# A change to a kernel

A Trainium2 kernel in Tile. Each change is traced through the code before it is run; then its result is given, and at the end why.

## The inputs

From the reference program:

~~~python
D_MODEL = 2048
BATCH = 1
SEQ = 512
DEPTH = 1
N_META = 16
CONV_W = D_MODEL // 2
N_CONV_GROUPS = 16
CONV_K = 3
RWKV_W = D_MODEL // 2
HEAD_N = 64
N_RWKV_HEADS = RWKV_W // HEAD_N
DECAY_LORA = 96
AAA_LORA = 96
GATE_LORA = 256
D_FF = 5632
FFN_K = 3
RMS_EPS = 1e-6
GN_EPS = 64e-5
DECAY_SCALE = math.exp(-0.5)
CONV_COLS = 3 * CONV_W
RWKV_COLS = 3 * RWKV_W + DECAY_LORA + AAA_LORA + GATE_LORA
IN_COLS = CONV_COLS + RWKV_COLS
kernel_name = "hymba_conv_rwkv7_hybrid_layer"
_drawn_inputs = setup_inputs
def setup_inputs(seed: int = 0) -> dict:
    key = jax.random.key(seed)
    ks = jax.random.split(key, 24)
    f32 = jnp.float32
    nrm = lambda k, shape, s: jax.random.normal(k, shape, f32) * s
    d = D_MODEL
    return {
        "x": nrm(ks[0], (BATCH, SEQ, d), 1.0),
        "meta_tokens": nrm(ks[1], (N_META, d), 1.0),
        "g_pre_mix": 1.0 + nrm(ks[2], (d,), 0.05),
        "w_in": nrm(ks[3], (d, IN_COLS), d ** -0.5),
        "conv_w": nrm(ks[4], (CONV_K, CONV_W), CONV_K ** -0.5),
        "mu_rwkv": jax.random.uniform(ks[5], (RWKV_COLS,), f32, 0.1, 0.9),
        "w_decay_up": nrm(ks[6], (DECAY_LORA, RWKV_W), 0.1 * DECAY_LORA ** -0.5),
        "w0": nrm(ks[7], (RWKV_W,), 0.5) - 0.5,
        "a_up": nrm(ks[8], (AAA_LORA, RWKV_W), 0.1 * AAA_LORA ** -0.5),
        "a0": nrm(ks[9], (RWKV_W,), 0.1),
        "g_up": nrm(ks[10], (GATE_LORA, RWKV_W), GATE_LORA ** -0.5),
        "k_k": 0.85 + nrm(ks[11], (RWKV_W,), 0.05),
        "k_a": 1.0 + nrm(ks[12], (RWKV_W,), 0.05),
        "r_k": nrm(ks[13], (N_RWKV_HEADS, HEAD_N), 0.1),
        "ln_x_w": 1.0 + nrm(ks[14], (RWKV_W,), 0.05),
        "ln_x_b": nrm(ks[15], (RWKV_W,), 0.02),
        "w_out": nrm(ks[16], (CONV_W + RWKV_W, d), (CONV_W + RWKV_W) ** -0.5),
        "g_post_mix": 1.0 + nrm(ks[17], (d,), 0.05),
        "g_pre_ffn": 1.0 + nrm(ks[18], (d,), 0.05),
        "w_gate_up": nrm(ks[19], (d, 2 * D_FF), d ** -0.5),
        "conv_ffn": nrm(ks[20], (FFN_K, D_FF), FFN_K ** -0.5),
        "w_down": nrm(ks[21], (D_FF, d), D_FF ** -0.5),
        "g_post_ffn": 1.0 + nrm(ks[22], (d,), 0.05),
    }
def setup_inputs(seed=0):
    import zlib
    import numpy as np
    out = dict(_drawn_inputs(seed))
    spreads = {}
    factors = {'w_decay_up': 8.0,
     'a_up': 3.415,
     'a0': 2.672,
     'k_k': 8.0,
     'ln_x_w': 3.116,
     'ln_x_b': 7.673}
    for name, (base, spread) in spreads.items():
        noise = np.random.default_rng([zlib.crc32(name.encode()), seed]).standard_normal(out[name].shape)
        drawn = base * np.exp(spread * noise) if base else spread * noise
        out[name] = __import__('jax').numpy.asarray(drawn.astype(out[name].dtype))
    for name, factor in factors.items():
        out[name] = (out[name] * factor).astype(out[name].dtype)
    return out
~~~

## The kernel

This version passes the check below. Parts that the changes do not touch are left out, as marked.

~~~python
import heapq
import math
from contextlib import ExitStack, contextmanager
import numpy as np
import concourse.bass as bass
import concourse.tile as tile
from concourse import mybir
F32 = mybir.dt.float32
F32R = mybir.dt.float32r
AF = mybir.ActivationFunctionType
ALU = mybir.AluOpType
AX = mybir.AxisListType
# ... lines 13 to 15 left out
SEQ = 512
META = 16
L = SEQ + META
KT = D // 128
CW = 1024
NP = 8
C = 32
# ... lines 23 to 26 left out
FF = 5632
NF = FF // 128
GF = 4
NG = NF // GF
EPS = 1e-6
GN_EPS = 64e-5
DS = math.exp(-0.5)
COLS = {}
NCOL = 0
for _n, _w in (("g_pre", KT), ("mu", 28), ("w0", NP), ("a0", NP), ("k_k", NP), ("k_a", NP), ("r_k", NP),
               ("lnw", NP), ("lnb", NP), ("conv_w", 3 * NP), ("g_post", KT), ("g_ffn", KT),
               ("conv_ffn", 3 * NF), ("g_post_ffn", KT)):
    COLS[_n] = NCOL
    NCOL += _w
T_WD, T_AD, T_GD, T_K, T_R, T_V, T_CC, T_CH, T_CB = 0, 1, 2, 4, 12, 20, 28, 36, 44
NT_IN = 52
KORD = (0, 1, 2, 3, 4, 5, 6, 8, 9, 10, 11, 12, 13, 14, 15, 7)
HW = 258
HA = 264
D1, D2, D3, F3 = 1.4, 1.5, 2.75, 0.85
NS, NSE, NDE, ND, SD = 3.0, 3.42, 8.0, 8.15, 13.0
PD1, PD2, PD3 = 4.69, 14.27, 1.82
LD, L1, L2, PO, FC = 4.5, 3.2, 3.0, 7.0, 0.68
I1, I2, I3, I4, I5, MD = 2.0, 3.5, 4.0, (29.0, 34.0, 34.0, 34.0), 5.0, 0.75
LAG, LATE = 7, 6
# ... lines 52 to 62 stand in the diff
TRIES = 8
LAND, GAP = 1.2, {"PE": 0.3, "DVE": 0, "ACT": 0, "POOL": 0, "SP": 0}
RANK = dict.fromkeys(("scan", "load", "inv", "ahead", "last", "prep", "lora", "norm", "lorain", "rkv", "conv"), 2)
class Tile:
    def __init__(self, pool, shape, dtype, kw):
        self.pool, self.shape, self.dtype, self.kw = pool, shape, dtype, kw
        self.key = (pool, kw.get("tag", kw.get("name")))
        self.bufs = kw.get("bufs", pool.bufs)
        self.real = None
        self.uses = []
        if pool.space == "dram":
            self.ids = np.arange(shape[0])
        else:
            g = -(-shape[0] // 32)
            self.ids = np.arange(g * int(np.prod(shape[1:]))).reshape([g] + list(shape[1:]))
        self.size = self.ids.size
    def get(self):
        if self.real is None:
            self.real = self.pool.real.tile(self.shape, self.dtype, **self.kw)
        return self.real
class View:
    def __init__(self, tile, ops, parts, ids):
        self.tile, self.ops, self.parts, self.ids = tile, ops, parts, ids
    @property
    def shape(self):
# ... lines 88 to 90 left out
    def __getitem__(self, key):
# ... lines 92 to 96 left out
        else:
            a, b, _ = k[0].indices(parts)
            parts, ids = b - a, ids[(slice(a // 32, -(-b // 32)),) + k[1:]]
        return self.then("__getitem__", (key,), {}, parts, ids)
    def rearrange(self, pattern, **kw):
        if self.tile.pool.space == "dram":
            return self.then("rearrange", (pattern,), kw, self.parts, self.ids)
        sides = []
        for side in pattern.split("->"):
            out, group = [], None
            for w in side.replace("(", " ( ").replace(")", " ) ").split():
                if w == "(":
                    group = []
                elif w == ")":
                    out.append(group)
                    group = None
                elif group is None:
                    out.append([w])
                else:
                    group.append(w)
            sides.append(out)
        size = {}
        for n, group in zip(self.ids.shape, sides[0]):
            known = 1
            for w in group:
                if w in kw:
                    size[w] = kw[w]
                    known *= kw[w]
            for w in group:
                if w not in size:
                    size[w] = n // known
        names = [w for g in sides[0] for w in g]
        ids = self.ids.reshape([size[w] for w in names])
        ids = ids.transpose([names.index(w) for g in sides[1] for w in g])
        ids = ids.reshape([int(np.prod([size[w] for w in g])) for g in sides[1]])
        return self.then("rearrange", (pattern,), kw, self.parts, ids)
    def unsqueeze(self, d):
        return self.then("unsqueeze", (d,), {}, self.parts, np.expand_dims(self.ids, d))
    def to_broadcast(self, shape):
        ids = np.broadcast_to(self.ids, (len(self.ids),) + tuple(shape[1:]))
        return self.then("to_broadcast", (shape,), {}, self.parts, ids)
    def bitcast(self, dtype):
        return self.then("bitcast", (dtype,), {}, self.parts, self.ids)
    def get(self):
        x = self.tile.get()
        for name, args, kw in self.ops:
            x = getattr(x, name)(*args, **kw)
        return x
# ... lines 145 to 150 left out
class Pool:
    def __init__(self, plan, real, bufs, space="sbuf"):
        self.plan, self.real, self.bufs, self.space = plan, real, bufs, space
    def tile(self, shape, dtype, **kw):
        t = Tile(self, shape, dtype, kw)
        return View(t, (), shape[0], t.ids)
class Engine:
    def __init__(self, plan, name, real):
        self.plan, self.name, self.real = plan, name, real
    def __getattr__(self, op):
        def call(*args, **kw):
            if self.plan.on:
                return self.plan.keep(self, op, args, kw)
            real = [x.get() if isinstance(x, View) else x for x in args]
            return getattr(self.real, op)(*real, **{k: x.get() if isinstance(x, View) else x for k, x in kw.items()})
        return call
class Plan:
    def __init__(self, tc):
        self.tc, self.on, self.kept, self.stage, self.rank, self.pe_rank = tc, False, [], 0, 2, 2
        self.head = 0.0
    @contextmanager
    def step(self, rank, pe=None):
        old = self.rank, self.pe_rank
        self.stage += 1
        self.rank, self.pe_rank = rank, rank if pe is None else pe
        yield
        self.rank, self.pe_rank = old
    def keep(self, engine, op, args, kw):
# ... lines 179 to 184 left out
        for a, write in [(a, False) for a in ins] + [(a, True) for a in outs]:
            if isinstance(a, View):
                m = a.mask()
                for j, n, w in a.tile.uses:
                    if (w or write) and n & m and j != x["i"]:
                        x["deps"].add(j)
                a.tile.uses.append((x["i"], m, write))
        self.kept.append(x)
    def slots(self):
        rings, seen = {}, {}
        for x in self.kept:
            for a in [x["out"]] + x["ins"]:
                if isinstance(a, View) and a.tile not in seen and a.tile.pool.space != "dram":
                    seen[a.tile] = True
                    ring = rings.setdefault(a.tile.key, [])
                    if len(ring) < a.tile.bufs:
                        ring.append(a.tile)
# ... lines 202 to 210 left out
    def time(self, x):
# ... lines 212 to 230 left out
        if e == "ACT":
            t = 0.15 + 0.00087 * n if psum else 0.19 + 0.00084 * n
            return t + (0.09 if isinstance(x["kw"].get("scale"), View) or isinstance(x["kw"].get("bias"), View) else 0)
# ... lines 234 to 243 left out
        return 0.155 + 0.00104 * n + (0.06 if isinstance(x["kw"].get("scalar"), View) else 0)
# ... lines 245 to 247 left out
    def two(self, x):
        e = x["engine"].name
        if e == "POOL":
            return x["op"] == "tensor_tensor"
        big = [a for a in x["ins"] if len(a.shape) > 1 and int(np.prod(a.ids.shape)) > 64]
        return e == "DVE" and len(big) > 1 and all(a.tile.pool.space == "sbuf" for a in big)
# ... lines 254 to 261 left out
    def order(self):
        self.slots()
        units, of, last = [], {}, None
        for x in self.kept:
            pe = x["engine"].name == "PE"
            if pe and last and last[-1]["out"].tile is x["out"].tile and last[-1]["stage"] == x["stage"]:
                last.append(x)
                of[x["i"]] = of[last[0]["i"]]
                continue
            units.append([x])
# ... lines 272 to 274 left out
        self.units, self.after = units, [[] for _ in units]
        self.before = [{of[j] for x in xs for j in x["deps"]} - {u} for u, xs in enumerate(units)]
        for u, vs in enumerate(self.before):
            for v in vs:
                self.after[v].append(u)
        self.cost = [sum(self.time(x) for x in xs) for xs in units]
        self.engine = [xs[0]["engine"].name for xs in units]
        self.kind = [0 if e == "SP" else xs[0]["rank"] for e, xs in zip(self.engine, units)]
        first = self.paths()
        best = None
        for _ in range(TRIES):
            began, ends = self.run(list(zip(self.kind, first)))
# ... lines 287 to 295 left out
    def paths(self):
# ... lines 297 to 299 left out
        for u in seq:
            for v in self.after[u]:
                left[v] -= 1
                if not left[v]:
                    seq.append(v)
        fill = [u for u in range(n) if self.kind[u] == FILL]
        then = dict(zip(fill, fill[1:]))
        at = [0.0] * n
        for u in reversed(seq):
            at[u] = min([at[v] - self.lag(u, v) for v in self.after[u]], default=0.0) - self.cost[u]
# ... lines 310 to 312 left out
    def back(self, ends):
        left, ready = [len(a) for a in self.after], [0.0] * len(self.units)
# ... lines 315 to 334 left out
    def run(self, rank):
# ... lines 336 to 339 left out
        free["PE"] = self.head
# ... lines 341 to 346 left out
        for _ in units:
# ... lines 348 to 355 left out
            if e in ("DVE", "POOL") and self.two(x):
                end, two = busy["POOL" if e == "DVE" else "DVE"]
                if two and end > t:
                    aside = [u]
                    while e == "DVE" and go[e] and self.two(units[aside[-1]][0]):
                        aside.append(heapq.heappop(go[e])[1])
                    u = aside.pop() if not self.two(units[aside[-1]][0]) else aside.pop(0)
# ... lines 363 to 365 left out
                    if self.two(x):
# ... lines 367 to 372 left out
            if e == "ACT":
                k = self.TABLE.get(x["kw"].get("func"), 0)
# ... lines 375 to 381 left out
            free[e], busy[e] = start + d, (start + d, self.two(x))
            dma = x["op"] == "dma_start"
            if dma and e == "POOL":
                ring.append((self.land(x, start + d), n))
            end = ring[-1][0] if dma and e == "POOL" else self.land(x, start + d) if dma else start + d + (0.22 if e == "PE" else 0)
            for v in self.after[u]:
# ... lines 388 to 393 left out
    def give(self):
        self.on = False
        with self.tc.manual_schedule():
            for x in self.order():
                getattr(x["engine"], x["op"])(*x["args"], **x["kw"])
        for x in self.kept:
            for a in [x["out"]] + x["ins"]:
                if isinstance(a, View):
                    a.tile.uses = []
        self.kept = []
def hymba(tc, I, out, ysp=None):
    nc = tc.nc
    plan = Plan(tc)
    V, S, G, PE, SP = (Engine(plan, n, e) for n, e in (("DVE", nc.vector), ("ACT", nc.scalar), ("POOL", nc.gpsimd),
                                                       ("PE", nc.tensor), ("SP", nc.sync)))
    ctx = ExitStack()
    def pool(ctx, name, bufs, kind="sbuf"):
        kw = {} if kind == "sbuf" else {"space": PSUM if kind == "psum" else DRAM}
        return Pool(plan, ctx.enter_context(tc.tile_pool(name=name, bufs=bufs, **kw)), bufs, kind)
    cp, ap, wp = pool(ctx, "cp", 1), pool(ctx, "ap", 1), pool(ctx, "wp", 2)
    mp, dp = pool(ctx, "mp", 2, "psum"), pool(ctx, "dp", 1, "dram")
    plan.on = True
# ... lines 416 to 418 left out
    z0 = cp.tile([128, 1], F32, name="z0")
    V.memset(z0, 0.0)
    S.activation(out=z0, in_=z0, func=AF.Copy, scale=1.0)
# ... lines 422 to 427 left out
    def wload(src, into=None):
        raw = wp.tile([128, 2 * HW], F32, name="raw", bufs=3)[:, :512]
        hi, lo = into or (wp.tile([128, 512], F32R, name="whi", bufs=3), wp.tile([128, 512], F32R, name="wlo", bufs=3))
        with plan.step(0.5):
            SP.dma_start(raw, src)
            S.copy(hi, raw)
            V.tensor_tensor(out=lo, in0=raw, in1=hi.bitcast(F32), op=ALU.subtract)
        return hi, lo
    def gemm(src, mov, spans, first=None, into=None, kept=None, parts=1):
        for ku in range(KT // 4):
# ... lines 438 to 441 left out
            for k4 in range(4):
                k = ku * 4 + k4
                ws = slice(k4 * 128, k4 * 128 + 128)
# ... lines 445 to 454 left out
    def fill(g):
        g = iter(g)
        while True:
            with plan.step(2, FILL):
# ... lines 459 to 463 left out
    def split(x, hi, lo, scale=None):
        if scale is None:
            S.copy(hi, x)
            V.tensor_tensor(out=lo, in0=x, in1=hi.bitcast(F32), op=ALU.subtract)
        else:
            S.activation(out=hi, in_=x, func=AF.Copy, scale=scale)
            V.scalar_tensor_tensor(out=lo, in0=x, scalar=scale, in1=hi.bitcast(F32), op0=ALU.mult, op1=ALU.subtract)
    def a_tiles(k, n):
        hi = ap.tile([128, L], F32R, name=f"ahi{k}")
        lo = ap.tile([128, L], F32R, name=f"alo{k}")
        return hi[:, :n], lo[:, :n]
    def rsqrt_guess(m, r, q):
        S.activation(out=r, in_=m, func=AF.Abs_reciprocal_sqrt)
        S.activation(out=q, in_=r, func=AF.Square)
        V.tensor_tensor(out=q, in0=m, in1=q, op=ALU.mult)
    def rms(ss, r, m, q, psp, tag, pb=2, eps=None, o=None):
        n = r.shape[-1]
        ps = psp.tile([128, 512], F32, name="psn", tag=tag, bufs=pb)[:, :n]
        for i, x in enumerate(ss):
            PE.matmul(ps, ones.to_broadcast([128, 128]), x, start=(i == 0), stop=(i == len(ss) - 1))
        if eps is None:
            V.tensor_scalar(out=m, in0=ps, scalar1=1.0 / D, scalar2=EPS, op0=ALU.mult, op1=ALU.add)
        else:
            V.scalar_tensor_tensor(out=m, in0=ps, scalar=1.0 / D, in1=eps, op0=ALU.mult, op1=ALU.add)
        rsqrt_guess(m, r, q)
        V.tensor_scalar(out=q, in0=q, scalar1=-0.5, scalar2=1.5, op0=ALU.mult, op1=ALU.add)
        V.tensor_tensor(out=r if o is None else o, in0=r, in1=q, op=ALU.mult)
    HL = ((0, 264), (264, 528))
    HY = ((0, 258), (258, TY))
    with ExitStack() as ctx1:
        p1, aux, stp = pool(ctx1, "p1", 1), pool(ctx1, "aux", 2, "psum"), pool(ctx1, "st", 2, "psum")
        par[0] = p1.tile([128, NMIX], F32, name="parm")
        SP.dma_start(par[0][:, :KT], I["par"][:, :KT])
# ... lines 497 to 501 left out
        for i in range(3):
            t = p1.tile([128, 2, 2, 64], F32, name=f"SUV{i}")
            G.memset(t, 0.0)
            SUV.append(t)
        AT = p1.tile([128, NC, 2, 2, C], F32, name="AT")
        G.memset(AT, 0.0)
        xs = []
        ss = []
        for k in range(KT):
            xr = p1.tile([128, LP], F32, name="krv"[k % 3], bufs=2)[:, :L]
            SP.dma_start(xr, I["xT"][k])
            if k == 1:
                SP.dma_start(par[0][:, KT:], I["par"][:, KT:NMIX])
                V.tensor_scalar(out=omu[:, :28], in0=par[0][:, COLS["mu"]:COLS["mu"] + 28], scalar1=-1.0, scalar2=1.0,
                                op0=ALU.mult, op1=ALU.add)
                V.tensor_scalar(out=omu[:, 28:], in0=par[0][:, COLS["k_a"]:COLS["k_a"] + NP], scalar1=-1.0, scalar2=1.0,
                                op0=ALU.mult, op1=ALU.add)
            if k == 2:
                V.memset(ones, 1.0)
                SP.dma_start(cst, I["cst"][:, 256:])
                SP.dma_start(par[1], I["par"][:, NMIX:])
            if k == 0:
                first = wload(I["w_in"][0][0])
            hi, lo = a_tiles(k, L)
            split(xr, hi, lo, pc("g_pre", k))
            xs.append((hi, lo))
            sq = p1.tile([128, LP], F32, name=("sg", "al", "t1", "t2", "t3", "Pi")[k if k < 2 else 2 + k % 4])[:, :L]
            S.activation(out=sq, in_=xr, func=AF.Square)
            if k < 2:
                ss.append(sq)
            else:
                (G, V)[k % 2].tensor_tensor(out=ss[k % 2], in0=ss[k % 2], in1=sq, op=ALU.add)
        norm1 = []
        def inproj(t, halves, into=None):
            ps = mp.tile([128, 2, 512], F32, name="mps")
            yield from gemm(I["w_in"][t], xs, [(ps[:, i, :b - a], a, b) for i, (a, b) in enumerate(halves)],
                            first if t == 0 else None, into, None, 1 if t in (T_WD, T_AD) else PARTS)
            return ps
        def evac(ps, t0, o, halves):
            rstd = norm1[0]
            with plan.step(0.6):
                if halves[0][1] - halves[0][0] == halves[1][1] - halves[1][0]:
                    n = halves[0][1] - halves[0][0]
                    a = halves[0][0]
# ... lines 546 to 548 left out
                else:
                    for i, (a, b) in enumerate(halves):
                        V.tensor_tensor(out=o[:, a - t0:b - t0], in0=ps[:, i, :b - a], in1=rstd[:, a:b], op=ALU.mult)
        def shift(ps, mi, o):
# ... lines 553 to 555 left out
            G.memset(zm[:, 0:1], 0.0)
            S.activation(out=zm[:, 1:], in_=z, func=AF.Copy, scale=pc("mu", mi))
            V.scalar_tensor_tensor(out=o, in0=z, scalar=omu[:, mi:mi + 1], in1=zm[:, :L], op0=ALU.mult, op1=ALU.add)
# ... lines 559 to 562 left out
        SP.dma_start(blk, I["cst"][:, 128:256])
# ... lines 564 to 579 left out
        def lora_in(t):
            if t == T_WD:
                wad = p1.tile(xr_shape, F32R, name="XR", bufs=2).rearrange("r c a p h t -> r (c a p h t)")
                wd, ad = inproj(t, HL), inproj(T_AD, HL, [
                    (wad[:, 1024 * i:1024 * i + 512], wad[:, 1024 * i + 512:1024 * i + 1024]) for i in range(KT // 4)])
                for _ in range(KT):
                    next(wd)
# ... lines 587 to 593 left out
                ps0 = yield from wd
                rstd = p1.tile([128, L], F32, name="rstd")
                m, q = p1.tile([128, LP], F32, name="t1"), p1.tile([128, LP], F32, name="t2")
                for a, b in HL:
                    rms([x[:, a:b] for x in ss], rstd[:, a:b], m[:, a:b], q[:, a:b], aux, "aux")
                norm1.append(rstd)
# ... lines 600 to 615 left out
        def lora(P, n):
# ... lines 617 to 620 left out
            raw = []
            for k in range(m // 128):
                raw.append(p1.tile([128, 128], F32, name="lr", bufs=2))
                SP.dma_start(raw[k], I["lora"][P, :, 128 * (n + k):128 * (n + k) + 128])
            yield 0, L1
            for k, x in enumerate(raw):
# ... lines 627 to 629 left out
            for k in range(m // 128):
                x, ws = lox[n + k], slice(128 * k, 128 * k + 128)
# ... lines 632 to 644 left out
        def rkv(P):
            for nm, T in (("k", T_K), ("r", T_R), ("v", T_V)):
                o = p1.tile([128, LP], F32, name=nm, bufs=2)
                G.memset(o[:, L:], 0.0)
                yield from shifted(T + P, o[:, :L])
                st[nm, P] = o
        def prep(P):
# ... lines 652 to 658 left out
            G.memset(sg[:, L:], 0.0)
            SP.dma_start(sg[:, :L], lsp[P][0])
            al = p1.tile([128, LP], F32, name="al")
            G.memset(al[:, L:], 0.0)
            SP.dma_start(al[:, :L], lsp[P][1])
            cs = sg
            for a, b in ((0, 9 * C), (9 * C, LP)):
                V.tensor_tensor_scan(out=cs[:, a:b], data0=smask[:, :b - a], data1=sg[:, a:b], initial=0.0, op0=ALU.mult,
                                     op1=ALU.add)
# ... lines 668 to 785 left out
        def load(s):
            inverses(s, 0)
            yield 0, SD
        def inverse(s):
# ... lines 790 to 793 left out
            H = C // 2
            tb = p1.tile([128, 2 * C * C + C], F32, name="tb")[:NQ]
            bb, tt = tb[:, :C * C + C], tb[:, C * C:]
# ... lines 797 to 901 left out
        def head_norm(P, tags):
# ... lines 903 to 936 left out
            if not ahead:
                g = p1.tile([128, L], F32, name="lo")
                SP.dma_start(g, lsp[P][2])
                V.scalar_tensor_tensor(out=yc, in0=yc, scalar=pc("lnb", P), in1=g, op0=ALU.add, op1=ALU.mult)
                SP.dma_start(ysp[NP + P], yc[:, T0:])
            else:
                o = p1.tile([128, LP], F32, name="k", bufs=2)[:, T0:L]
                V.scalar_tensor_tensor(out=o, in0=yc[:, T0:], scalar=pc("lnb", P), in1=g[:, T0:], op0=ALU.add,
# ... lines 945 to 949 left out
        def conv(j):
# ... lines 951 to 954 left out
            G.tensor_tensor(out=zc, in0=zc, in1=zh, op=ALU.mult)
# ... lines 956 to 958 left out
            S.activation(out=u, in_=zc[:, 0:TY], func=AF.Copy, scale=pc("conv_w", j))
            for i in (1, 2):
                V.scalar_tensor_tensor(out=u, in0=zc[:, i:i + TY], scalar=pc("conv_w", i * NP + j), in1=u,
                                       op0=ALU.mult, op1=ALU.add)
            zb = p1.tile([128, TY], F32, name="z", bufs=2)
            evac(ps, T0, zb, HB)
            (G if j < NP - 1 else V).tensor_tensor(out=u, in0=u, in1=zb, op=ALU.mult)
# ... lines 966 to 971 left out
        def task(name, gen, after, rank):
            tasks.append([rank, name, gen, after, 0.0])
        loras = [("lora", i, n) for i in range(NP) for n in range(3)]
        for P in range(NP):
# ... lines 976 to 981 left out
            if p:
                task(("inv", s), inverse(s), [("prep", P)], 0)
                task(("ahead", s), ahead(s), [("prep", P)] + ([("scan", s - 1)] if s else loras), 0)
                task(("load", s), load(s), [("inv", s)] + ([("half", s - 1)] if s else []), 0)
                task(("scan", s), scan(s), [("ahead", s), ("load", s)] + ([("scan", s - 1)] + ([("norm", s - 2)] if s > 1 else []) if s else []), 0)
# ... lines 987 to 999 left out
        while tasks or any(fills) or cur:
# ... lines 1001 to 1004 left out
            if go:
# ... lines 1006 to 1011 left out
                try:
                    with plan.step(RANK[t[1][0]]):
# ... lines 1014 to 1032 left out
            try:
                with plan.step(RANK[cur[0][0]], FILL):
# ... lines 1035 to 1040 left out
        for i, k in enumerate(KORD):
# ... lines 1042 to 1046 left out
            yf.append(a_tiles(i, 2 * HA))
            ys.append([x[:, :TY] for x in yf[i]])
            split(yr, *ys[i])
        plan.give()
    with ExitStack() as ctx2:
        p2, ps2 = pool(ctx2, "p2", 1), pool(ctx2, "ps2", 1, "psum")
        WB = {"R": 5, "H": 3, "O": 3}
        h = p2.tile([128, KT, TY], F32, name="acc", bufs=1)
        hsp = dp.tile([KT + 1, 128, SEQ], F32, name="hsp")
        def two():
            return p2.tile([128, 2, 258], F32, name="q", bufs=3)
        def small(n=258):
            return two()[:, 0, :n]
        def wide(name="raw"):
            if name == "raw":
                return wp.tile([128, 2 * HW], F32, name="raw", bufs=3)
            return p2.tile([128, 2 * HW], F32, name=name, bufs=1)
        def big(tag, dtype=F32R):
            return p2.tile([128, 1024], dtype, name=tag, bufs=WB[tag])
        def rms2(ss, r, o=None):
            n = r.shape[-1]
            m = small(n)
            rms(ss, r, m, small(n), ps2, "d", o=o)
            return m
        def rms1(i):
            o = ps2.tile([128, 512], F32, name="r1p", tag="d", bufs=2)[:, :HY[i][1] - HY[i][0]]
            with plan.step(0):
                rms2([ss[i], sq[i]], r1[i], o)
            r1[i] = o
        def by_half(t):
            return [t[:, i * HW:i * HW + b - a] for i, (a, b) in enumerate(HY)]
        ss, r1 = by_half(wide("hxh")), by_half(wide("hxl"))
        hs = [a_tiles(m, 2 * HA) for m in range(KT)]
        WIN = ((0, 258), (256, TY))
        sq = [None, None]
        def mixed(x, m, i):
            a, b = HY[i]
            sq[i] = ss[i] if m == 0 else small(b - a)
            with plan.step(0 if m >= KT - 2 else 2):
                S.activation(out=sq[i], in_=x, func=AF.Square)
            if 0 < m < KT - 1:
                G.tensor_tensor(out=ss[i], in0=ss[i], in1=sq[i], op=ALU.add)
            S.activation(out=h[:, m, a:b], in_=x, func=AF.Copy, scale=pc("g_post", m))
        def residual(i):
            a, b = HY[i]
            c, d = WIN[i]
            for m in range(0, KT, 2):
                x, src = h[:, m:m + 2, a:b], I["xT"][m:m + 2, :, T0 + a:T0 + b]
                V.tensor_tensor(out=x, in0=x, in1=r1[i].unsqueeze(1).to_broadcast([128, 2, b - a]), op=ALU.mult)
                for n in range(2):
                    G.dma_start(x[:, n], src[n], accum_op=ALU.add)
                for n in (m, m + 1):
                    with plan.step(1):
                        split(h[:, n, c:d], *act(n, i), pc("g_ffn", n))
                if i:
                    SP.dma_start(hsp[m:m + 2].rearrange("m p t -> p m t"), h[:, m:m + 2, 2:])
# ... lines 1103 to 1110 left out
        H = KT // 2
        def block(n):
            return p2.tile([128, H, 2, 258], F32R, name=f"tt{n}", bufs=1)
        def plus(o, x, y):
            V.tensor_tensor(out=o, in0=x, in1=y, op=ALU.add)
        def less(o, x, y):
            V.tensor_tensor(out=o, in0=x, in1=y, op=ALU.subtract)
        def load(src):
            raw = big("R", F32)
            SP.dma_start(raw, src)
            return raw
        def parted(raw, hi=None, lo=None):
            hi, lo = hi or [big("H")], lo or [big("O")]
            n = 1024 // len(hi)
            for i, x in enumerate(hi):
                S.copy(x, raw[:, i * n:i * n + n])
            n = 1024 // len(lo)
            for i, x in enumerate(lo):
                hn = len(hi) * n // 1024
                hp = hi[0][:, i * n:i * n + n] if len(hi) == 1 else hi[i]
                V.tensor_tensor(out=x, in0=raw[:, i * n:i * n + n], in1=hp.bitcast(F32), op=ALU.subtract)
            def at(parts, c):
                n = 1024 // len(parts)
                return parts[c // n][:, c % n:c % n + 128]
            return lambda c: at(hi, c), lambda c: at(lo, c)
        T2, T3, T4 = (block(n) for n in range(3))
        def sums(j):
            y = [big(n, F32)[:, :TY] for n in ("RR" if j else "HO")]
            for x, k in zip(y, (j, H + j)):
                SP.dma_start(x, ysp[KORD[k]])
            t = two()
# ... lines 1142 to 1148 left out
        plan.head = HEAD
        for m in range(MS):
            plan.on = m >= MP
            for _ in range(JS[m]):
                sums(next(left))
            t = mp.tile([128, 2, 512], F32, name="mps")
            ps = [t[:, i] for i in range(2)]
            run(fill(gemm(I["w_out"][m], ys, [half(ps, i)[0] for i in range(2)])))
            for i in range(2):
                mixed(ps[i][:, :HY[i][1] - HY[i][0]], m, i)
            if m == 1:
                for x, o in zip(yf[:H], y12):
# ... lines 1161 to 1165 left out
        for j in range(H):
            y = again(j, wide()[:, :TY])
# ... lines 1168 to 1174 left out
        def product(raw, x, o=None, start=True):
            o = ps2.tile([128, 512], F32, name="u", bufs=2)[:, :258] if o is None else o
            w = parted(raw)
            for p, q in ((0, 0), (0, 1), (1, 0)):
                with plan.step(2, FILL):
# ... lines 1180 to 1183 left out
        def pair(n):
            a22, a21, a11, a12 = (load(I["w_pair"][n, i]) for i in (3, 2, 0, 1))
            s1 = big("R", F32)
            plus(s1, a21, a22)
            k = two()
# ... lines 1189 to 1196 left out
            c = product(a11, Y11, mp.tile([128, 2, 512], F32, name="mps")[:, 0, :258])
# ... lines 1198 to 1216 left out
        for n, m in enumerate(range(KT - 2, KT)):
            kw = p2.tile([128, KT // 4, 2, 512], F32R, name=f"tt{n}", bufs=1)
            keep = [(kw[:, ku, 0], kw[:, ku, 1]) for ku in range(KT // 4)]
            if n == 0:
                ps = [ps2.tile([128, 512], F32, name="u", bufs=2) for _ in range(2)]
            else:
                t = mp.tile([128, 2, 512], F32, name="mps")
                ps = [t[:, i] for i in range(2)]
            run(fill(gemm(I["w_out"][m - KT + 2 + MS], ys, half(ps, 0), into=keep)))
            mixed(half(ps, 0)[0][0], m, 0)
            last.append((ps, keep))
        for j in range(H):
            for x, o in zip(yf[j], y12[j]):
# ... lines 1230 to 1232 left out
        for m, (ps, keep) in zip(range(KT - 2, KT), last):
# ... lines 1234 to 1242 left out
        rb = wide("rb")
        rw = [rb[:, i * HW:i * HW + 258] for i in range(2)]
# ... lines 1245 to 1254 left out
        def chain(f, zg, up, i0=0, i1=2, s=None):
            s = {} if s is None else s
            z3 = zg.rearrange("p (i t) -> p i t", i=2)[:, i0:i1]
            r3 = rb.rearrange("p (i t) -> p i t", i=2)[:, i0:i1]
            w = slice(256 * i0, 256 * i1)
            def half3(x):
                return x[:, w].rearrange("p (i t) -> p i t", t=256)
            def c0():
                G.tensor_tensor(out=z3[:, :, :258], in0=z3[:, :, :258], in1=r3[:, :, :258], op=ALU.mult)
            def c1():
                if "u" not in s:
                    s["u"] = wide()
                S.activation(out=half3(s["u"]), in_=z3[:, :, 0:256], func=AF.Copy, scale=pc("conv_ffn", f))
            def c2():
                u3 = half3(s["u"])
                for i in (1, 2):
                    V.scalar_tensor_tensor(out=u3, in0=z3[:, :, i:i + 256], scalar=pc("conv_ffn", i * NF + f),
                                           in1=u3, op0=ALU.mult, op1=ALU.add)
# ... lines 1273 to 1281 left out
            def c4():
                if f not in hid:
                    if f % GF < 3:
                        hid[f] = [wp.tile([128, 512], F32R, name=n, bufs=3) for n in ("whi", "wlo")]
                    else:
                        hid[f] = [p2.tile([128, 2 * HW], F32R, name=n, bufs=1)[:, :SEQ] for n in ("hxh", "hxl")]
                split(s["u"][:, w], *[x[:, w] for x in hid[f]])
            return [c0, c1, c2, c3, c4]
        def plain(f, ps, pu):
            zg = wide()
            for i in range(2):
                S.copy(zg[:, i * HW:i * HW + 258], ps[i])
            return chain(f, zg, pu)
        def first(f, n):
            t = mp.tile([128, 2, 512], F32, name="mps")
            u = ps2.tile([128, 512], F32, name="u", bufs=2)
# ... lines 1298 to 1304 left out
        for b in range(4):
            def pair(n):
                return [wp.tile([128, 512], F32R, name=n, bufs=3) for _ in range(2)]
            w0.append(parted(load(I["w_gu"][0, b]), None if b < 3 else pair("whi"), None if b < 3 else pair("wlo")))
        for b in range(4):
            if b % 2 == 0:
                t = p2.tile([128, 2, 2, 1024], F32R, name=f"tt{b // 2}", bufs=1)
            w1.append(parted(load(I["w_gu"][1, b]), [t[:, b % 2, 0]], [t[:, b % 2, 1]]))
        def beside():
            yield from residual(1)
            sb = [wide() for _ in range(2)]
            for j in range(H):
                for n in (2 * j, 2 * j + 1):
                    x = sb[j % 2] if n < 4 and n % 2 == 0 else two().rearrange("p a b -> p (a b)")
                    S.activation(out=x[:, :TY], in_=h[:, n], func=AF.Square)
                    if x is not sb[j % 2]:
                        V.tensor_tensor(out=sb[j % 2][:, :TY], in0=sb[j % 2][:, :TY], in1=x[:, :TY], op=ALU.add)
                yield
            norms.append(sb)
        def normed(o, m, c):
            for i in range(o.shape[1]):
                S.activation(out=o[:, i], in_=h[:, m + i, c:c + 258], func=AF.Copy, scale=pc("g_ffn", m + i))
            return o
        def sums(X2, X3):
            for j in range(0, H, 2):
                x = normed(two(), j, 0)
                t = normed(wide().rearrange("p (a b) -> p a b", a=2), j, 256)
# ... lines 1332 to 1335 left out
                u = normed(two(), H + j, 256)
# ... lines 1337 to 1342 left out
        def last_sum(X2, j, n):
            x = normed(two()[:, :n], H + j, 0)
            t = wide().rearrange("p (a b) -> p a b", a=2)[:, :n]
            V.tensor_tensor(out=t, in0=X2[:, j:j + n, 0].bitcast(F32), in1=X2[:, j:j + n, 1].bitcast(F32), op=ALU.add)
# ... lines 1347 to 1364 left out
        for i, (c, d) in enumerate(HY):
            m2 = rms2([x[:, c:d] for x in sb], rb[:, i * HW + 2 * i:i * HW + 2 * i + d - c])
            SP.dma_start(hsp[KT, :, 256 * i:256 * i + 256], m2[:, 2 - 2 * i:])
        V.tensor_copy(rb[:, HW:HW + 2], rb[:, 256:258])
# ... lines 1369 to 1371 left out
        for f in (2, 3):
            t = mp.tile([128, 2, 512], F32, name="mps")
            ff.append(([t[:, i, :258] for i in range(2)],
                       [ps2.tile([128, 512], F32, name="du"[f - 2], bufs=2)[:, :256] for _ in range(2)]))
            n = 0
            for b in (0, 2, 1, 3):
                w = parted(load(I["w_gu"][f, b]))
# ... lines 1379 to 1390 left out
            chains.append(plain(f, *ff[f]))
# ... lines 1392 to 1394 left out
        acc = p2.tile([128, KT, SEQ], F32, name="acc", bufs=1)
# ... lines 1396 to 1402 left out
        ev = {}
        def at(k, fn, *a):
            ev.setdefault(k, []).append(lambda: fn(*a))
        def seven(f):
            b = len(units)
            s = {}
            def get(n, i):
                s[n] = load(I["w_gu"][f, i])
            def total(e, o, x, y, op):
                e.tensor_tensor(out=s[o], in0=s[x], in1=s[y], op=op)
            def s1():
                s["s1"] = big("R", F32)
                total(V, "s1", "a21", "a22", ALU.add)
            at(b - 6, get, "a22", 3)
            at(b - 5, get, "a21", 2)
            at(b - 4, get, "a11", 0)
            at(b - 2, s1)
            at(b - 2, get, "a12", 1)
            at(b - 1, total, V, "a11", "s1", "a11", ALU.subtract)
            at(b, total, G, "a21", "a22", "a11", ALU.subtract)
            at(b, total, V, "s1", "a12", "a11", ALU.subtract)
            def kept(n):
                def post(o):
                    s[n] = small()
                    S.copy(s[n], o)
                return post
            def p3(o):
                s["zg"] = wide()
                plus(s["zg"][:, HW:HW + 258], o, s["u2"])
            def p7(o):
                s["zu"] = wide()
# ... lines 1434 to 1438 left out
            def unit(raw, x, bank, post, go=False):
                u = {}
                def prep():
                    u["w"] = parted(s[raw])
                def pe():
                    if bank is None:
                        o = ps2.tile([128, 512], F32, name="u", bufs=2)[:, :258]
                    else:
                        if not go:
                            s["xy", bank] = mp.tile([128, 2, 512], F32, name="mps")
                        o = s["xy", bank][:, 0, :258]
# ... lines 1450 to 1457 left out
                units.append((prep, pe, lambda: post(u["o"])))
# ... lines 1459 to 1466 left out
            if f < NF - 1:
                def step(i):
                    if i == 0:
                        s["chain"] = chain(f, s["zg"], s["zu"])
                    s["chain"][i]()
                for i in range(5):
                    at(e - 1 + (i if i < 4 or f % GF else 9), step, i)
            else:
                two = {}
                def begin(i):
                    s["c", i] = chain(f, s["zg"], s["zu"], i, i + 1, two)
# ... lines 1478 to 1486 left out
                ev["rest"] = rest
        def down_pe(g, m, pd, w, a, b, ii):
            for i in ii:
                xs_ = hid[g * GF + i]
                for pi, (p, q) in enumerate(((0, 0), (0, 1), (1, 0))):
                    PE.matmul(pd, w[p](512 * (m % 2) + 128 * i), xs_[q][:, a:b], start=(i == 0 and pi == 0),
                              stop=(i == GF - 1 and pi == 2))
        def add_up(g, m, pd, a, b):
            if g == 0:
                S.copy(acc[:, m, a:b], pd)
            else:
                V.tensor_tensor(out=acc[:, m, a:b], in0=acc[:, m, a:b], in1=pd, op=ALU.add)
        def down(g, n):
            k = len(units)
            u = {}
            def get():
                u["raw"] = load(I["w_down"][g, n])
            at(k - 5, get)
            def prep():
                u["w"] = parted(u["raw"])
            def pe():
                u["o"] = [ps2.tile([128, 512], F32, name="ud"[n % 2], bufs=2) for _ in range(2)]
                for i in range(2):
                    down_pe(g, 2 * n + i, u["o"][i], u["w"], 0, SEQ, range(GF))
            def post():
                for i in range(2):
                    add_up(g, 2 * n + i, u["o"][i], 0, SEQ)
            units.append((prep, pe, post))
        for f in range(4, NF):
            seven(f)
            if f % GF == 0:
                for n in range(KT // 2):
                    down(f // GF - 1, n)
        for i, k in enumerate((0, 1, 2, 3, 4)):
            at(k, chains[3][i])
        for i, j in enumerate(range(J4, H)):
            at(1 + i, last_sum, T2, j, 1)
        for k in range(-6, K0):
            with plan.step(2, FILL):
                if k >= 0:
                    units[k][1]()
            with plan.step(2):
                if k > 0:
                    units[k - 1][2]()
                for e in ev.pop(k, []):
                    e()
                if 0 <= k + 2 < len(units):
                    units[k + 2][0]()
        plan.give()
        with tc.manual_schedule(engines={mybir.EngineType.PE}):
            with tc.manual_schedule(engines={mybir.EngineType.DVE, mybir.EngineType.Activation, mybir.EngineType.Pool}):
                for k in range(K0, len(units)):
                    units[k][1]()
                    units[k - 1][2]()
                    for e in ev.pop(k, []):
# ... lines 1542 to 1627 stand in the diff
    r = {}
    x = np.concatenate([A["meta_tokens"], A["x"][0]], axis=0)
    r["xT"] = x.T.reshape(KT, 128, L)
    def tiles(w):
        k, n = w.shape
        return w.reshape(k // 512, 4, 128, n // 128, 128).transpose(3, 0, 2, 1, 4).reshape(n // 128, k // 512, 128, 512)
    w = A["w_in"]
    o = 3 * CW
    def pad(a, n):
        return np.concatenate([a, np.zeros(a.shape[:-1] + (n - a.shape[-1],), a.dtype)], axis=-1)
    o3 = o + 3 * CW
    cols = [pad(w[:, o3:o3 + 96], 128), pad(w[:, o3 + 96:o3 + 192], 128), w[:, o3 + 192:o3 + 448],
            w[:, o + CW:o + 2 * CW], w[:, o:o + CW], w[:, o + 2 * CW:o + 3 * CW],
            w[:, CW:2 * CW], w[:, 2 * CW:3 * CW], w[:, :CW]]
    r["w_in"] = tiles(np.concatenate(cols, axis=1))
    w = A["w_out"].reshape(KT, 128, D)[list(KORD)].reshape(D, D)
    a, b = 128 * MS, D - 256
    r["w_out"] = tiles(np.concatenate([w[:, :a], w[:, b:]], axis=1))
    r["w_pair"] = w[:, a:b].reshape(2, KT // 2, 128, -1, 2, 128).transpose(3, 4, 0, 2, 1, 5).reshape(-1, 4, 128, 1024)
    r["w_gu"] = A["w_gate_up"].reshape(2, KT // 2, 128, 2, NF, 128).transpose(4, 3, 0, 2, 1, 5).reshape(NF, 4, 128, 1024)
    r["w_down"] = A["w_down"].reshape(NG, GF, 128, KT // 2, 2, 128).transpose(0, 3, 2, 4, 1, 5).reshape(
        NG, KT // 2, 128, 1024)
    def up(w):
        w = w.reshape(-1, NP, 128).transpose(1, 0, 2)
        return np.concatenate([w, np.zeros((NP, 128 - w.shape[1], 128), w.dtype)], axis=1)
# ... lines 1653 to 1674 left out
def kernel(**inputs):
# ... lines 1676 to 1680 left out
    I = {k: nc.dram_tensor(k + "_dram", v.shape, mybir.dt.from_np(v.dtype), kind="ExternalInput").ap()
         for k, v in arrays.items()}
    out = nc.dram_tensor("out_dram", (KT, 128, SEQ), F32, kind="ExternalOutput").ap()
    with tile.TileContext(nc, schedule_with_timeline_sim=True) as tc:
        hymba(tc, I, out)
    r = run_bass_kernel_spmd(nc, [{k + "_dram": v for k, v in arrays.items()}], core_ids=[0])
    got = np.asarray(r.results[0]["out_dram"])
    return np.ascontiguousarray(got.reshape(D, SEQ).T)[None]
~~~

## The check

Each version is built for the chip and then run in the instruction-level simulator with its race detector on. The run must end, and the outputs must be finite and agree with the reference within bounds. A version can fail by a data race, a semaphore race, a deadlock, NaN or inf, wrong values, a read of memory that it has not written, or a refusal by the build. The simulator fills memory that was never written with NaN and refuses most reads of bytes that still belong to an earlier tile. Tile gives a tile its slot at its first write; tiles of one tag take their slots in the order in which the code first writes them, while other ready work may be reordered; a deadlock over slots is found when the kernel is built.

## Change 1, to the kernel above

~~~diff
--- before.py
+++ after.py
@@ -52,11 +52,11 @@
 PARTS = 3
 N1, N2 = 9, 5
 J4 = 6
-N4 = 2
 K0 = 4
 MS = 6
 MP, JS, HEAD = 2, (0, 0, 3, 3, 2, 0), 8.0
-GSUMS = ((0, 4, 8), (0, 2, 4, 8, 10))
+GSUMS = ((0, 4, 8, 12), (0, 4, 8, 12))
+SPLIT, NSQ, HEAD3 = 128, (1, 2), 4.0
 HOP = {"PE": 0.6, "DVE": 0.4, "ACT": 0.4, "POOL": 0.4, "SP": 3.0}
 FILL = 9
 DGE = 2048
@@ -1542,86 +1542,80 @@
                         e()
                     if k + 2 < len(units):
                         units[k + 2][0]()
+        plan.on, plan.head = True, HEAD3
+        with plan.step(1):
             units[-1][2]()
             ev.pop("rest")()
-            assert not ev, ev
-            HS = SEQ // 2
-            wd = []
-            def last_w(n):
-                if n == len(wd):
-                    raw = load(I["w_down"][NG - 1, n])
-                    if n < 2:
-                        wd.append(parted(raw))
-                    else:
-                        two = [a_tiles(2 * n - 4 + i, SEQ) for i in range(2)]
-                        wd.append(parted(raw, *zip(*two)))
-                return wd[n]
-            def last_down(a, b, after):
-                def bank(m):
-                    return ps2.tile([128, 512], F32, name="ud"[m % 2], bufs=2)[:, :b - a]
-                early = {m: bank(m) for m in range(4 if a else 0)}
-                for m in early:
-                    down_pe(NG - 1, m, early[m], last_w(m // 2), a, b, range(GF - 1))
-                for m in range(KT):
-                    pd = early.get(m) or bank(m)
-                    down_pe(NG - 1, m, pd, last_w(m // 2), a, b, range(GF - 1 if m in early else 0, GF))
+        assert not ev, ev
+        LAST = (SPLIT, SEQ), (0, SPLIT)
+        wd = []
+        def last_w(n):
+            if n == len(wd):
+                raw = load(I["w_down"][NG - 1, n])
+                if n < 2:
+                    wd.append(parted(raw))
+                else:
+                    two = [a_tiles(2 * n - 4 + i, SEQ) for i in range(2)]
+                    wd.append(parted(raw, *zip(*two)))
+            return wd[n]
+        hh = [p2.tile([128, H, SEQ], F32, name=f"tt{n}", bufs=1) for n in range(2)]
+        m2 = p2.tile([128, SEQ], F32, name="tt2", bufs=1)
+        ss3 = [wide()[:, :b - a] for a, b in LAST]
+        s3 = [wide()[:, :b - a] for a, b in LAST[:1]]
+        s3.append(p2.tile([128, 2 * HW], F32, name="rb", bufs=1)[:, :SPLIT])
+        r3 = []
+        def some(n):
+            return two().rearrange("p a b -> p (a b)")[:, :n]
+        def last_part(i):
+            a, b = LAST[i]
+            def bank(m):
+                return ps2.tile([128, 512], F32, name="ud"[m % 2], bufs=2)[:, :b - a]
+            def down_some(m, o, ii):
+                for f in ii:
+                    with plan.step(2, FILL):
+                        down_pe(NG - 1, m, o, last_w(m // 2), a, b, (f,))
+            sqs = [ss3[i]]
+            early = {m: bank(m) for m in range(0 if i else 4)}
+            for m in early:
+                down_some(m, early[m], range(GF - 1))
+            for m in range(KT):
+                pd = early.get(m) or bank(m)
+                down_some(m, pd, range(GF - 1 if m in early else 0, GF))
+                with plan.step(0 if m >= KT - 3 else 2):
                     add_up(NG - 1, m, pd, a, b)
-                    after(m)
-            halves = (HS, SEQ), (0, HS)
-            hh = [p2.tile([128, H, SEQ], F32, name=f"tt{n}", bufs=1) for n in range(2)]
-            m2 = p2.tile([128, SEQ], F32, name="tt2", bufs=1)
-            s3_, r3_ = wide(), wide()
-            ss3, r3 = ([t[:, i * HW:i * HW + HS] for i in range(2)] for t in (s3_, r3_))
-            sqs = [None, None]
-            def square(i):
-                a, b = halves[i]
-                def f(m):
                     if i == 0 and m == 2:
-                        V.tensor_scalar(out=z0, in0=acc[:, 0, a:a + 1], scalar1=0.0, scalar2=1.0, op0=ALU.mult,
-                                        op1=ALU.add)
+                        V.tensor_scalar(out=z0, in0=acc[:, 0, a:a + 1], scalar1=0.0, scalar2=1.0, op0=ALU.mult, op1=ALU.add)
                         S.activation(out=z0, in_=z0, func=AF.Abs_reciprocal_sqrt)
-                    if m == 0:
-                        sqs[i] = [ss3[i]]
-                    x = ss3[i] if m == 0 else small(HS)
+                    x = ss3[i] if m == 0 else some(b - a)
                     S.activation(out=x, in_=acc[:, m, a:b], func=AF.Square)
-                    if 0 < m < KT - 1 - i:
+                    if 0 < m < KT - NSQ[i]:
                         G.tensor_tensor(out=ss3[i], in0=ss3[i], in1=x, op=ALU.add)
-                    if m >= KT - 1 - i:
-                        sqs[i].append(x)
+                    if m >= KT - NSQ[i]:
+                        sqs.append(x)
+                with plan.step(1):
                     S.activation(out=acc[:, m, a:b], in_=acc[:, m, a:b], func=AF.Copy, scale=pc("g_post_ffn", m))
-                return f
-            def finish(i, m, n):
-                a, b = halves[i]
-                o = acc[:, m:m + n, a:b]
-                V.tensor_tensor(out=o, in0=o, in1=r3[i].unsqueeze(1).to_broadcast([128, n, HS]), op=ALU.mult)
-                e = G if m in GSUMS[i] else V
-                e.tensor_tensor(out=o, in0=o, in1=hh[m // H][:, m % H:m % H + n, a:b], op=ALU.add)
-            def store(i, m, n):
-                a, b = halves[i]
-                SP.dma_start(out[m:m + n, :, a:b].rearrange("m p t -> p m t"), acc[:, m:m + n, a:b])
-            def rms3(i):
-                n = HS
-                rms(sqs[i], r3[i], small(n), small(n), ps2, "u", eps=m2[:, slice(*halves[i])])
-            last_down(*halves[0], square(0))
-            for m in range(0, KT, 4):
-                SP.dma_start(hh[m // H][:, m % H:m % H + 4], hsp[m:m + 4].rearrange("m p t -> p m t"))
-            SP.dma_start(m2, hsp[KT])
-            S.activation(out=m2, in_=m2, func=AF.Copy, scale=EPS)
-            with tc.manual_schedule(engines={mybir.EngineType.DVE}):
-                second = square(1)
-                def after(m):
-                    second(m)
-                    if m == N4:
-                        rms3(0)
-                    if N4 < m <= N4 + 8:
-                        finish(0, 2 * (m - N4 - 1), 2)
-                        if (m - N4) % 2 == 0:
-                            store(0, 2 * (m - N4 - 2), 4)
-                last_down(*halves[1], after)
-                rms3(1)
+            o = mp.tile([128, 2, 512], F32, name="mps")[:, 0, :b - a]
+            with plan.step(0):
+                rms(sqs, s3[i], some(b - a), some(b - a), ps2, "u", eps=m2[:, a:b], o=o)
+            r3.append(o)
+        def finish(i, m, n):
+            a, b = LAST[i]
+            o = acc[:, m:m + n, a:b]
+            V.tensor_tensor(out=o, in0=o, in1=r3[i].unsqueeze(1).to_broadcast([128, n, b - a]), op=ALU.mult)
+            e = G if m in GSUMS[i] else V
+            e.tensor_tensor(out=o, in0=o, in1=hh[m // H][:, m % H:m % H + n, a:b], op=ALU.add)
+            SP.dma_start(out[m:m + n, :, a:b].rearrange("m p t -> p m t"), o)
+        last_part(0)
+        for m in range(0, KT, 4):
+            SP.dma_start(hh[m // H][:, m % H:m % H + 4], hsp[m:m + 4].rearrange("m p t -> p m t"))
+        SP.dma_start(m2, hsp[KT])
+        S.activation(out=m2, in_=m2, func=AF.Copy, scale=EPS)
+        last_part(1)
+        for i in range(2):
+            with plan.step(1):
                 for m in range(0, KT, 2):
-                    finish(1, m, 2)
-                    store(1, m, 2)
+                    finish(i, m, 2)
+        plan.give()
     ctx.close()
 def layout(np, inp):
     A = {k: np.asarray(v) for k, v in inp.items()}
~~~

### Trace

1. The diff, hunk by hunk.
- Constants: `N4` is removed, `GSUMS` changes, and `SPLIT, NSQ, HEAD3 = 128, (1, 2), 4.0` are added.
- The last unit's post and `ev.pop("rest")()` move out of the manual blocks into a kept plan with `plan.on = True`.
- `LAST = (SPLIT, SEQ), (0, SPLIT)`: the parts are columns 128..512 and 0..128, in place of two halves of 256.
- `hh` (tags tt0, tt1) and `m2` (tag tt2) keep their shapes. `ss3` takes two `raw` tiles, `s3` one `raw` tile and one `rb` tile.
- `last_part(i)` joins the down products, squares and scaling, and now also runs `rms(...)` with output in an `mps` PSUM tile.
- The loads of `hh` and `m2`, and the scaling of `m2` by EPS, stand after `last_part(0)`.
- `finish` now stores also; both parts finish after `last_part(1)`, then `plan.give()` emits everything.

2. Columns and shapes. Part 0 has b - a = 384 and part 1 has 128. `some(384)` slices a `q` tile of 2 * 258 = 516 elements, `wide()` has 2 * HW = 516, and a bank has 512. Each fits. The two spans cover 0..512 once, and `finish` runs m = 0, 2, ..., 14 with n = 2, so all 16 row blocks are stored. Closed.

3. Accumulation groups. In part 0, `early` holds m = 0..3 in tags u, d, u, d with `bufs=2`, so four separate slots. `down_some(m, early[m], range(GF - 1))` issues f = 0, 1, 2, and later range(3, 4) issues f = 3. In `down_pe` the start flag is `i == 0 and pi == 0` and the stop flag is `i == GF - 1 and pi == 2`, so splitting into `(f,)` calls leaves one start and one stop per group. The four open groups lie in different banks. The Trainium skill's PSUM page warns of a second `first_mm` clearing an open group only in the same bank and quadrant. Here m = 4 takes tag u only after the m = 0 bank has been read by `add_up`. In part 1 `range(0 if i else 4)` is empty and every m runs f = 0..3. Closed.

4. Do the squares reach the norm completely? Part 0: m = 0 writes `ss3[0]`, m = 1..14 are added (`0 < m < 15`), and m = 15 is appended. Part 1: m = 1..13 are added, 14 and 15 appended. That gives 16 squares each. In part 1, x14, x15 and `m` hold three `q` slots. `q` of `rms` then needs x14's slot, whose matmul read precedes it. Closed.

5. The `raw` ring with 3 slots: first writes in code order are `ss3[0]`, `s3[0]`, `ss3[1]`, and the chain tiles of the last f finish in `rest` before them. `s3[1]` takes `rb`, whose last older use is the chain multiply by `r3`. That tag keeps `bufs=1` and size 2 * HW. No new space is needed.

6. PSUM tiles: `o = mp.tile([128, 2, 512], F32, name="mps")[:, 0, :b - a]` is needed twice, and `mp` has 2 slots. Both stay live until `finish`, and no further `mps` tile is asked for. Written by DVE as F32 and read by DVE with one PSUM input beside `acc` in SBUF, this is legal by the same page. The POOL add in `finish` reads only `acc` and `hh`, both in SBUF. Closed.

7. The plan keeps a store whose destination is `out`, a plain DRAM access pattern rather than a View. `slots` and `give` guard with `isinstance(a, View)`. The bodies of `time` and the landing estimate are left out, so nothing is concluded from them.

8. Who writes `m2` before its first read? The allocation `m2 = p2.tile([128, SEQ], F32, name="tt2", bufs=1)` writes nothing. The first call is `last_part(0)`. After m = 15 its tail executes:
`rms(sqs, s3[i], some(b - a), some(b - a), ps2, "u", eps=m2[:, a:b], o=o)`
with a = 128, b = 512. In `rms` the `eps is None` test is false, so
`V.scalar_tensor_tensor(out=m, in0=ps, scalar=1.0 / D, in1=eps, ...)`
reads `m2[:, 128:512]`. The two lines that fill it,
`SP.dma_start(m2, hsp[KT])` and `S.activation(out=m2, in_=m2, func=AF.Copy, scale=EPS)`, come after the return of `last_part(0)`. In the removed code `rms3(0)` was called at m == N4 of the second half, after both fill lines, so the read did follow the write.

9. Could the plan put the load first? `keep` walks operations in code order. For the read it records a use of `m2` and finds no earlier writer, so no dependency on a load exists. For the later DMA it runs `if (w or write) and n & m and j != x["i"]: x["deps"].add(j)`. The mask of the whole tile overlaps the mask of 128..512 and the new access is a write, so the DMA depends on the read. The plan is therefore bound to emit the read first and the load after it, even though SP units carry rank 0. `manual_schedule` keeps that emitted order, and dependencies between the real instructions follow it: a write after a read.

10. What does the read meet? The `m2` tile has had no write when DVE reads it. Tag tt2 previously belonged to the third `block`, so its bytes hold or belong to another tile. A tile obtains its slot only at its first write, and that write comes after this read. Whichever point reports it, the first fault is a read of a tile nobody has written. Values would be wrong afterwards too, since eps would be foreign data, but that is downstream.

11. The same question for `hh`: its only reads are in `finish`, called after `last_part(1)`, and its loads stand before that. Closed. `last_part(1)` reads `m2[:, 0:128]` after the load and scaling. Closed. `r3[0]` is appended before `finish(0, ...)`. Closed. `hid[43]` is completed by `rest` before the first f = 3 matmul in kept order. Closed.

12. Weighing. Slots, banks, groups and shapes hold up as far as printed. The read of `m2[:, 128:512]` in the first `rms` precedes every write of that tile on every schedule the plan can choose, because the recorded dependency points from read to load. The forecast is a read of unwritten memory. A build-time stop over the missing slot, or NaN, are less likely faces of the same fault.

Verdict before the run: it reads memory that it has not written, or goes out of bounds (chance of passing: 3 in 100).

### Result

The version read memory that it had not written, or went out of bounds.

~~~text
RuntimeError: Attempt to read data for sbuf tensor tt2_27525 (id: 3072) accessed memory that's potentially conflicting with
  - tt2_13731 (line 81, 
~~~

## Trying a fix

Steps 8 to 10 found it: tt2_27525 is the new `m2`, read by `rms` before its DMA, while tt2_13731 is an earlier holder of that tag; the rest is cut. The load and the EPS scaling must precede `last_part(0)`; the `hh` loads need not move.

~~~diff
--- before.py
+++ after.py
@@ -1606,9 +1606,9 @@
             e.tensor_tensor(out=o, in0=o, in1=hh[m // H][:, m % H:m % H + n, a:b], op=ALU.add)
             SP.dma_start(out[m:m + n, :, a:b].rearrange("m p t -> p m t"), o)
+        SP.dma_start(m2, hsp[KT])
+        S.activation(out=m2, in_=m2, func=AF.Copy, scale=EPS)
         last_part(0)
         for m in range(0, KT, 4):
             SP.dma_start(hh[m // H][:, m % H:m % H + 4], hsp[m:m + 4].rearrange("m p t -> p m t"))
-        SP.dma_start(m2, hsp[KT])
-        S.activation(out=m2, in_=m2, func=AF.Copy, scale=EPS)
         last_part(1)
         for i in range(2):
~~~

The plan now records the DMA and the scaling as writers of `m2` before either `rms` reads it, so the read depends on both. No tile or slot is added. The DMA may make the SP queue wait for the last use of the old tt2 tile, but that use belongs to units issued earlier, so no cycle is seen. What remains is a fault in the ordering of the `raw`, `q` or `mps` slots that the first one hid. Chance of passing: 84 in 100.

The patched version passed the check.

The run confirms that the patch cures the fault; the patched version was not run on a chip. It keeps the whole change and gives up only the later place of the `m2` load and of its scaling in the recorded order. "must precede `last_part(0)`" is too strict: preceding the `rms` call inside it is enough, so that is another place to mend. That the last use of the old tt2 tile lies in earlier units is a guess at left-out lines.

## Why change 1 failed

The deciding rule is that most reads of bytes still belonging to an earlier tile are refused, this one by `V.scalar_tensor_tensor` among them, and that a tile gets its slot at its first write; both rules come from the stated check. Before the change `rms3(0)` ran at `m == N4` of the second half, after both fill lines, and that protected the read.

A chip would be harmed as well (not run): the code orders the load after the read, so columns 128 to 511 would take their epsilon term from foreign bytes.

The trace in hindsight. The trace reached the real cause. Step 8 decided it, step 9 showed from `keep` that no plan order could reverse the two, and step 10 foretold the clash with an earlier holder of tag tt2. Recounted: 16 squares per part, 384 and 128 columns, four early banks. The result settles the reporting point left open in step 12: the read itself is refused, with no stop of the build and no NaN. Step 5's claim about `rest` and step 11's about `hid[43]` rest on left-out lines; step 7 left `time` open, and the patched version passes with the same store.

To carry over. When a reduction or norm is folded into a function that used to run before its side inputs were loaded, check that each such input is written, in recorded order, before the read; a planner that derives dependencies from code order turns a late load into a write after the read.
